# A change to a kernel

A Trainium2 kernel in raw Bass. Each change is traced through the code before it is run; then its result is given, and at the end why.

## The inputs

From the reference program:

~~~python
D_MODEL = 1024
BATCH = 1
SEQ = 256
DEPTH = 2
N_MIXERS = 2
N_DIFF = (DEPTH + 1) // 2
N_RET = DEPTH // 2
DA_HEADS = 8
DA_HEAD_DIM = 64
DA_V_DIM = 2 * DA_HEAD_DIM
Q_BLOCK = 128
RET_HEADS = 4
RET_DK = 256
RET_DV = 512
RET_CHUNK = 128
N_EXPERTS = 64
TOP_K = 8
N_GROUPS = 8
TOPK_GROUPS = 4
EXPERT_FF = 256
SHARED_FF = 256
ROUTED_SCALE = 2.5
DISPATCH_BLOCK = 128
EPS = 1e-6
kernel_name = "hybrid_diffattn_retnet_moe_adaln"
_drawn_inputs = setup_inputs
def setup_inputs(seed: int = 0) -> dict:
    key = jax.random.key(seed)
    ks = jax.random.split(key, 25)
    D, F, SF, E = D_MODEL, EXPERT_FF, SHARED_FF, N_EXPERTS
    nrm = lambda k, shape, s: jax.random.normal(k, shape, jnp.float32) * s
    gain = lambda k, shape: 1.0 + 0.02 * jax.random.normal(k, shape, jnp.float32)
    ret_in = 2 * RET_HEADS * RET_DK + 2 * RET_HEADS * RET_DV
    return {
        "x": nrm(ks[0], (BATCH, SEQ, D), 1.0),
        "c": nrm(ks[1], (BATCH, D), 1.0),
        "norm_mix": gain(ks[2], (DEPTH, D)),
        "norm_ffn": gain(ks[3], (DEPTH, D)),
        "ada_w": nrm(ks[4], (DEPTH, D, 6 * D), 0.5 * D ** -0.5),
        "ada_b": nrm(ks[5], (DEPTH, 6 * D), 0.02),
        "da_w_in": nrm(ks[6], (N_DIFF, D, 6 * DA_HEADS * DA_HEAD_DIM), D ** -0.5),
        "da_w_out": nrm(ks[7], (N_DIFF, DA_HEADS * DA_V_DIM, D), (DA_HEADS * DA_V_DIM) ** -0.5),
        "da_lq1": nrm(ks[8], (N_DIFF, DA_HEAD_DIM), 0.1),
        "da_lk1": nrm(ks[9], (N_DIFF, DA_HEAD_DIM), 0.1),
        "da_lq2": nrm(ks[10], (N_DIFF, DA_HEAD_DIM), 0.1),
        "da_lk2": nrm(ks[11], (N_DIFF, DA_HEAD_DIM), 0.1),
        "da_subln": gain(ks[12], (N_DIFF, DA_V_DIM)),
        "ret_w_in": nrm(ks[13], (N_RET, D, ret_in), D ** -0.5),
        "ret_w_out": nrm(ks[14], (N_RET, RET_HEADS * RET_DV, D), (RET_HEADS * RET_DV) ** -0.5),
        "ret_gn": gain(ks[15], (N_RET, RET_HEADS * RET_DV)),
        "router_w": nrm(ks[16], (DEPTH, D, E), D ** -0.5),
        "router_b": nrm(ks[17], (DEPTH, E), 0.01),
        "exp_w1": nrm(ks[18], (DEPTH, E, D, F), D ** -0.5),
        "exp_w3": nrm(ks[19], (DEPTH, E, D, F), D ** -0.5),
        "exp_w2": nrm(ks[20], (DEPTH, E, F, D), F ** -0.5),
        "sh_w1": nrm(ks[21], (DEPTH, D, SF), D ** -0.5),
        "sh_w3": nrm(ks[22], (DEPTH, D, SF), D ** -0.5),
        "sh_w2": nrm(ks[23], (DEPTH, SF, D), SF ** -0.5),
        "final_norm": gain(ks[24], (D,)),
    }
def setup_inputs(seed=0):
    import zlib
    import numpy as np
    out = dict(_drawn_inputs(seed))
    spreads = {}
    factors = {'da_lk1': 4.382, 'da_lq2': 4.776, 'ret_gn': 6.727, 'final_norm': 2.847}
    for name, (base, spread) in spreads.items():
        noise = np.random.default_rng([zlib.crc32(name.encode()), seed]).standard_normal(out[name].shape)
        drawn = base * np.exp(spread * noise) if base else spread * noise
        out[name] = __import__('jax').numpy.asarray(drawn.astype(out[name].dtype))
    for name, factor in factors.items():
        out[name] = (out[name] * factor).astype(out[name].dtype)
    return out
~~~

## The kernel

This version passes the check below. Parts that the changes do not touch are left out, as marked.

~~~python
import math
from contextlib import ExitStack
import concourse.bass as bass
from concourse import mybir
F32 = mybir.dt.float32
BF16 = mybir.dt.bfloat16
F32R = mybir.dt.float32r
I32 = mybir.dt.int32
ALU = mybir.AluOpType
ACT = mybir.ActivationFunctionType
AX_X = mybir.AxisListType.X
P = 128
EPS = 1e-6
RING = 12
TW = 2048
SLOTS = 64
DA_HEADS, DA_DH = 8, 64
RET_HEADS, RET_DK = 4, 256
GROUPS, TOPG, TOPK = 8, 4, 8
ROUTED_SCALE = 2.5
FAR = 1e30
LATER = [(1, s) for s in range(4)] + [(0, s) for s in range(2, 6)] + [(1, 4), (1, 5)]
AT_PROJ = [2, 5, 8, 11]
AT_ITEM = [1, 3, 6, 9, 12, 15]
# ... lines 25 to 41 left out
def trunk(nc, x, c, norm_mix, norm_ffn, ada_w, ada_b, da_w_in, da_w_out, da_lq1, da_lk1, da_lq2, da_lk2,
          da_subln, ret_w_in, ret_w_out, ret_gn, router_w, router_b, exp_w1, exp_w3, exp_w2,
          sh_w1, sh_w3, sh_w2, final_norm, out):
    _, T, D = x.shape
    TC, KD = T // P, D // P
    E = router_w.shape[2]
    PAIRS = E // 2
    NH = D // 512
    LAM_INIT = 0.8 - 0.6 * math.exp(-0.3 * 0)
    DEPTH = 2
    DA_ITEMS = 2 * DA_HEADS
    order, MOE0 = plan_stream()
    where = {key: n for n, key in enumerate(order) if key[0] != "pad"}
    loads = [sum(1 for m in range(n % RING, n + 1, RING) if order[m][0] != "pad") for n in range(len(order))]
    assert all(MOE0[l] % 2 == 0 for l in range(DEPTH))
    with ExitStack() as ctx:
        def sb(name, shape, dt=F32):
            return ctx.enter_context(nc.sbuf_tensor(name, shape, dt))
        def sb2(name, width):
            with nc.sbuf_tensor(name + "_r", [P, width], F32R) as as_f32r:
                pass
            return sb(name, [P, width]), as_f32r
        def sem(name):
            return ctx.enter_context(nc.semaphore(name))
        ring, ring_r = zip(*(sb2(f"ring{i}", 2 * TW) for i in range(RING // 2)))
        X = sb("X", [P, TC, D])
        HH, HH_r = sb2("HH", 2 * TC * D)
        h = HH[:, 0:TC * D].rearrange("p (c d) -> p c d", c=TC)
        hT_hi = HH_r[:, TC * D:].rearrange("p (k t) -> p k t", k=KD)
        mods, mods_r = sb2("mods", 6 * D)
        gains = mods[:, :].rearrange("p (s d) -> p s d", s=6)
        hT_full = mods[:, 0:2 * D].rearrange("p (k t) -> p k t", k=KD)
        hT_lo = mods_r[:, 0:2 * D].rearrange("p (k t) -> p k t", k=KD)
# ... lines 75 to 82 left out
        before = sb("before", [P, GROUPS, GROUPS])
        mod_T = sb("mod_T", [P, DEPTH, 6, KD])
# ... lines 85 to 100 left out
        banks = [ctx.enter_context(nc.psum_tensor(f"bank{i}", [P, 512], F32)) for i in range(8)]
        mod_dram = nc.dram_tensor("mod_dram", [DEPTH, 6, D], F32, kind="Internal").ap()
# ... lines 103 to 126 left out
        high = {("mix_in", 0): (arena_r[:, 10240:12288], arena_r[:, 6144:8192]),
                ("mix_in", 1): (mods_r[:, 3 * D:5 * D], HH_r[:, 0:2 * D]),
                ("mix_out", 0): (arena_r[:, 4096:6144], arena_r[:, 10240:12288]),
                ("mix_out", 1): (mods_r[:, 3 * D:5 * D], arena_r[:, 8192:10240]),
                ("shared", 0): (arena_r[:, 10240:12288], arena_r[:, 3072:5120]),
                ("shared", 1): (arena_r[:, 10240:12288], arena_r[:, 3072:5120])}
        rw_hi = arena_r[:, 8192:9216].rearrange("p (k m) -> p k m", k=KD)
        rw_lo = arena_r[:, 9216:10240].rearrange("p (k m) -> p k m", k=KD)
# ... lines 135 to 139 left out
        S = arena_r[:, 5120:5376]
# ... lines 141 to 147 left out
        scoreT = arena[:, 6784:7040]
# ... lines 149 to 181 left out
        w_hi, w_lo, w_lo_pool, rw_split, oT_full, oT_hi, oT_split = (
            sem(n) for n in ("w_hi", "w_lo", "w_lo_pool", "rw_split", "oT_full", "oT_hi", "oT_split"))
        rows0_turned, rows_stored = sem("rows0_turned"), sem("rows_stored")
        gate_and_moe_mods, gate1_in, last_gain = sem("gate_and_moe_mods"), sem("gate1_in"), sem("last_gain")
        sumsq, meansq, root, h_ready, h_turned, hT_act, hT_dve, hT_rounded, hT_split = (
            sem(n) for n in ("sumsq", "meansq", "root", "h_ready", "h_turned", "hT_act", "hT_dve", "hT_rounded", "hT_split"))
# ... lines 188 to 197 left out
        scoresT_ready = sem("scoresT_ready")
# ... lines 199 to 201 left out
        U = [{n: sem(f"{n}{l}") for n in (
# ... lines 203 to 208 left out
        written = sem("written")
        def tile_src(key):
            kind, l, i = key
            if kind == "ada":
# ... lines 213 to 221 left out
            return w.rearrange("(p k) n -> p k n", k=KD) if i < 2 else w.rearrange("(p b) n -> p b n", b=2)
        def slot(n):
            return ring[n % RING // 2][:, (n % 2) * TW:(n % 2 + 1) * TW]
        def slot_r(n):
            return ring_r[n % RING // 2][:, (n % 2) * TW:(n % 2 + 1) * TW]
        def tile_in(n):
            return slot(n).rearrange("p (k n) -> p k n", k=KD)
        def tile_out(n):
            return slot(n).rearrange("p (b n) -> p b n", b=2)
        def arrived(eng, n):
            eng.wait_ge(landed[n % RING], 16 * loads[n])
        split = [("mix_in", 0, i) for i in range(12)] + [("mix_out", 0, i) for i in range(4)] + [("shared", 0, i) for i in range(2)]
        split += [("mix_in", 1, i) for i in range(24)] + [("mix_out", 1, i) for i in range(8)] + [("shared", 1, i) for i in range(2)]
        by_pool = [("shared", l, 1) for l in range(DEPTH)]
        by_dve = [key for key in split if key not in by_pool]
        def parts_of(key):
            kind, l, i = key
            hi, lo = high[kind, l][i % 2], slot_r(where[key])
            if kind == "mix_out":
                return [a.rearrange("p (b n) -> p b n", b=2) for a in (hi, lo)]
            return [a.rearrange("p (k n) -> p k n", k=KD) for a in (hi, lo)]
        block = ctx.enter_context(nc.Block())
        @block.sync
        def _(sp):
            def load(n, src):
                out_rows = order[n][0] == "mix_out" or order[n][0:3:2] == ("shared", 2)
                sp.dma_start(tile_out(n) if out_rows else tile_in(n), src).then_inc(landed[n % RING], 16)
            def load_expert(l, t, e):
                n = MOE0[l] + t
                w = (exp_w1, exp_w3, exp_w1, exp_w3, exp_w2, exp_w2)[t % 6][l][bass.ds(e + (0, 0, 1, 1, 0, 1)[t % 6], 1), :, :]
                if t % 6 < 4:
                    sp.dma_start(tile_in(n), w.rearrange("o (p k) n -> p (o k) n", k=KD)).then_inc(landed[n % RING], 16)
                else:
                    sp.dma_start(tile_out(n), w.rearrange("o (p b) n -> p (o b) n", b=2)).then_inc(landed[n % RING], 16)
            units = [sp.alloc_register(f"sp_units{l}") for l in range(DEPTH)]
            def pair_used(l, t, q):
                if t == 0:
                    sp.reg_add(units[l], units[l], sp.value_load(npass[0:1, bass.ds(q, 1)], min_val=1, max_val=4))
                if t in (0, 4):
                    sp.wait_ge(U[l]["up_done" if t == 0 else "down1"], sp.snap(units[l], min_val=1, max_val=128))
# ... lines 262 to 283 left out
        def _(pool):
            steps = [0]
            def step(ins):
                ins.then_inc(pool_step, 1)
                steps[0] += 1
                pool.wait_ge(pool_step, steps[0])
            nc.gpsimd.memset(arena[:, 6912:7680], 0.0).then_inc(rows_zero, 1)
            nc.gpsimd.memset(arena[:, 8192:10240], 0.0).then_inc(rows_zero, 1)
            pool.wait_ge(rows_zero, 2)
            for q in range(4):
# ... lines 294 to 313 left out
            step(nc.gpsimd.affine_select(out=before[:, :, :], in_=before[:, :, :], compare_op=ALU.is_gt, fill=0.0, base=0,
                                         pattern=[[1, GROUPS], [-1, GROUPS]], channel_multiplier=0))
            nc.gpsimd.memset(ret_s[:, :], 0.0).then_inc(pool_consts, 1)
            def store_rows(l, first, at, count):
                pool.wait_ge(rows_ready, at + count)
                for q in range(4):
                    pool.dma_start(mod_dram[l, first:first + count].rearrange("s (q n) -> q s n", q=4)[q:q + 1],
                                   mrow[32 * q:32 * q + 1, at:at + count, :]).then_inc(rows_stored, 16)
            def spread(l, first, count, done):
                for s in range(first, first + count):
                    pool.dma_start(gains[:, s, :], mod_dram[l, s:s + 1, :].broadcast_to([P, D])).then_inc(done, 16)
            def turn_mods(l, first):
                pool.dma_start(mod_T[:, l, first:first + 2, :],
                               mod_dram[l, first:first + 2].rearrange("s (p k) -> p s k", k=KD)
                               ).then_inc(mod_T_in[2 * l + first // 3], 16)
# ... lines 329 to 336 left out
            pool.wait_ge(proj_done, 12)
            nc.gpsimd.memset(HH[:, 2560:3840], 0.0).then_inc(rows_zero, 1)
            store_rows(1, 0, 0, 4)
            store_rows(0, 2, 4, 4)
# ... lines 341 to 343 left out
            spread(0, 2, 4, gate_and_moe_mods)
            store_rows(1, 4, 8, 2)
            pool.wait_ge(rows_stored, 192)
            turn_mods(1, 3)
            pool.wait_ge(x_new, 2)
            spread(1, 2, 1, gate1_in)
            for l in range(DEPTH):
                u = U[l]
                pool.wait_ge(out_done, (4, 12)[l])
                pool.wait_ge(late_consts_in, 16 * 5)
                step(nc.gpsimd.tensor_copy(rw_hi, rw[:, :, :]))
                nc.gpsimd.tensor_tensor(rw_lo, rw[:, :, :], rw_hi, ALU.subtract).then_inc(rw_split, 1)
                key = by_pool[l]
                pool.wait_ge(w_hi, split.index(key) + 1)
                nc.gpsimd.tensor_tensor(slot_r(where[key]), slot(where[key]), high["shared", l][1], ALU.subtract).then_inc(w_lo_pool, 1)
                pool.wait_ge(part_hi, l + 1)
                nc.gpsimd.tensor_tensor(h, h, parts[:, :, 0, :], ALU.subtract).then_inc(rest_ready, 1)
                pool.wait_ge(rest_ready, l + 1)
                pool.wait_ge(part_mid, l + 1)
                nc.gpsimd.tensor_tensor(parts[:, :, 2, :], h, parts[:, :, 1, :], ALU.subtract).then_inc(parts_ready, 1)
                pool.wait_ge(sh_up, l + 1)
                nc.gpsimd.memset(y.bitcast(F32), 0.0).then_inc(u["bank0_read"], 1)
                if l == 1:
                    pool.wait_ge(x_new, 6)
# ... lines 368 to 372 left out
                with pool.Fori(0, PAIRS) as q:
                    n = pool.value_load(npass[0:1, bass.ds(q, 1)], min_val=1, max_val=4)
                    with pool.Fori(0, n) as i:
                        g = pool.snap(unit, min_val=0, max_val=127)
                        pool.wait_ge(u["S_turned"], g + 1)
                        nc.gpsimd.tensor_tensor(rk, rank.rearrange("p e c -> p (e c)")[:, bass.ds(q * 4, 4)],
                                                pass_base.rearrange("p a b -> p (a b)")[:, bass.ds(i * 4, 4)], ALU.add
                                                ).then_inc(u["cols_ready"], 1)
                        pool.wait_ge(u["cols_ready"], g + 1)
                        pool.reg_add(unit, unit, 1)
                        for j in range(2):
                            for tc in range(TC):
                                m = TC * j + tc
                                ins = nc.gpsimd.tensor_scalar(Pg[:, tc, SLOTS * j:SLOTS * (j + 1)], slot_no[:, :],
                                                              rk[:, m:m + 1], None, ALU.is_equal)
                        ins.then_inc(u["onehot_ready"], 1)
                if l == 0:
                    pool.wait_ge(out_done, 12)
                    spread(1, 3, 3, gate_and_moe_mods)
        @block.scalar
        def _(act):
            act.dma_start(cT[:, :], c.rearrange("o (p k) -> p (o k)", k=KD)).then_inc(c_in, 16)
            act.dma_start(X[:, :, :], x[0].rearrange("(c p) d -> p c d", p=P)).then_inc(x_in, 16)
            for i, v in enumerate((da_lq1, da_lk1, da_lq2, da_lk2)):
# ... lines 397 to 400 left out
            def release(k):
                act.sem_inc(tiles_used, k)
            norms = [0]
            def norm_stats():
                n = norms[0]
                for tc in range(TC):
                    if n == 0:
                        act.wait_ge(x_in, 16)
                    else:
                        act.wait_ge(x_new, TC * (n - 1) + tc + 1)
                    nc.scalar.activation(h[:, tc, :], X[:, tc, :], ACT.Square, accum_out=ss[:, tc:tc + 1]
                                         ).then_inc(sumsq, 1)
                act.wait_ge(meansq, n + 1)
                nc.scalar.activation(rs[:, 0:TC], ss[:, 0:TC], ACT.Sqrt).then_inc(root, 1)
                norms[0] += 1
            def evict_hT():
                n = norms[0] - 1
                act.wait_ge(mod_T_in[n], 1 if n == 0 else 16)
                for m in (0, 2):
                    act.wait_ge(h_turned, 4 * n + m + 1)
                    for kk in range(2):
                        k = 2 * m + kk
                        ins = nc.scalar.activation(hT_full[:, k, :], banks[m][:, T * kk:T * kk + T], ACT.Identity,
                                                   scale=mod_T[:, n // 2, 3 * (n % 2) + 1, k:k + 1],
                                                   bias=mod_T[:, n // 2, 3 * (n % 2), k:k + 1])
                    ins.then_inc(hT_act, 1)
                for m in range(4):
                    if m % 2 == 0:
                        act.wait_ge(hT_act, 2 * n + m // 2 + 1)
                    else:
                        act.wait_ge(hT_dve, 2 * n + m // 2 + 1)
                    nc.scalar.copy(hT_hi[:, 2 * m:2 * m + 2, :], hT_full[:, 2 * m:2 * m + 2, :]).then_inc(hT_rounded, 1)
            def round_w(*key):
                if key in split:
                    arrived(act, where[key])
                    nc.scalar.copy(high[key[0:2]][key[2] % 2], slot(where[key])).then_inc(w_hi, 1)
            norm_stats()
            for hd in range(RET_HEADS):
                log_g = math.log1p(-(2.0 ** (-5.0 - hd)))
                act.wait_ge(decay_arg, hd + 1)
                nc.scalar.activation(decay[:, hd, :], decay[:, hd, :], ACT.Exp, scale=log_g).then_inc(decay_exp, 1)
            act.wait_ge(lam_sums, 1)
            nc.scalar.activation(lexp[:, :], lsum[:, :], ACT.Exp).then_inc(lam_exp, 1)
            for s in range(2):
                act.wait_ge(ada_done, s + 1)
                release(4)
            proj = [0]
            def evict_proj(dst, func=None):
                act.wait_ge(proj_done, proj[0] + 1)
                src = banks[3 + proj[0] % 4][:, :].rearrange("p (m t) -> p m t", m=2)
                if func is None:
                    nc.scalar.copy(dst, src).then_inc(proj_out, 1)
                else:
                    nc.scalar.activation(dst, src, func).then_inc(proj_out, 1)
                proj[0] += 1
                release(1)
            def mixer_out(l, tiles):
                for i in range(tiles):
                    act.wait_ge(out_done, (0 if l == 0 else 4) + i + 1)
                    release(1)
                    round_w("mix_out", l, i + 2)
            def moe(l):
                round_w("shared", l, 0)
                norm_stats()
                evict_hT()
                round_w("shared", l, 1)
                act.wait_ge(logits_done, l + 1)
                nc.scalar.activation(scoreT, banks[2][:, 0:T], ACT.Sigmoid).then_inc(scoresT_ready, 1)
                act.wait_ge(h_full, l + 1)
                nc.scalar.copy(parts[:, :, 0, :], h).then_inc(part_hi, 1)
                act.wait_ge(rest_ready, l + 1)
                nc.scalar.copy(parts[:, :, 1, :], h).then_inc(part_mid, 1)
                act.wait_ge(sh_up, l + 1)
                nc.scalar.activation(sg, banks[0][:, :], ACT.Silu).then_inc(sh_silu, 1)
                release(2)
                act.wait_ge(sh_down, l + 1)
                release(MOE0[l] - where["shared", l, 2])
                act.wait_ge(route_ready, l + 1)
                u = U[l]
                unit = act.alloc_register(f"act_unit{l}")
                act.reg_mov(unit, 0)
                with act.Fori(0, PAIRS) as q:
                    n = act.value_load(npass[0:1, bass.ds(q, 1)], min_val=1, max_val=4)
                    with act.Fori(0, n) as i:
                        g = act.snap(unit, min_val=0, max_val=127)
                        act.wait_ge(u["gathered"], g * 2 + 1)
                        nc.scalar.copy(xg[:, 0:4, :], banks[2][:, :].rearrange("p (k n) -> p k n", k=4)).then_inc(u["xg_lo"], 1)
                        act.wait_ge(u["up_done"], g + 1)
                        nc.scalar.activation(sg[:, 0:256], banks[1][:, 0:256], ACT.Silu).then_inc(u["silu_done"], 1)
                        act.wait_ge(u["eh_turned"], g + 1)
                        nc.scalar.copy(ehT, banks[2][:, 0:256].rearrange("p (b n) -> p b n", b=2)).then_inc(u["ehT_ready"], 1)
                        for hf in range(NH):
                            act.wait_ge(u[f"down{hf}"], g + 1)
                            nc.scalar.copy(y[:, 0, 512 * hf:512 * hf + 512], banks[hf][:, :]).then_inc(u["y_hi"], 1)
                        act.reg_add(unit, unit, 1)
            def evict_aT(n):
                act.wait_ge(a_turned, n + 1)
                W = P * (1 + n % 2)
                nc.scalar.copy(da_aT[:, n % 2, 0:1 + n % 2, :], banks[5 + n % 2][:, 0:W].rearrange("p (b q) -> p b q", q=P)
                               ).then_inc(aT_ready, 1)
            def square_o(n):
                act.wait_ge(o_ready, n + 1)
                if n >= 2:
                    act.wait_ge(o_sumsq, n - 1)
                nc.scalar.activation(da_junk[:, n % 2, :], da_o[:, n % 2, n // 2, :], ACT.Square,
                                     accum_out=ss[:, DA_HEADS * (n % 2) + n // 2:DA_HEADS * (n % 2) + n // 2 + 1]
                                     ).then_inc(o_sumsq, 1)
# ... lines 508 to 521 left out
            for i in range(12):
# ... lines 523 to 529 left out
                if i in AT_PROJ:
                    act.wait_ge(ada_done, 2 + AT_PROJ.index(i) + 1)
                    release(4)
            act.wait_ge(rows_zero, 3)
# ... lines 534 to 537 left out
            for n in range(2 * DA_HEADS):
                W = P * (1 + n % 2)
                if n >= 2 and n - 2 in AT_ITEM:
                    act.wait_ge(ada_done, 6 + AT_ITEM.index(n - 2) + 1)
                    release(4)
                act.wait_ge(s_ready, n + 1)
                for m in range(2):
                    nc.scalar.activation(da_s[:, n % 2, m, 0:W], da_s[:, n % 2, m, 0:W], ACT.Exp, scale=0.125,
                                         bias=soft[:, 0, n, m:m + 1], accum_out=soft[:, 1, n, m:m + 1]).then_inc(exp_done, 1)
                if n >= 1:
                    evict_aT(n - 1)
# ... lines 549 to 607 left out
        def _(pe):
            def ada(l, s, bank):
                tiles = [where["ada", l, 4 * s + q] for q in range(4)]
                for n in tiles:
                    arrived(pe, n)
                for k in range(KD):
                    for q in range(4):
                        ins = nc.tensor.matmul(bank[32 * q:32 * q + 32, :],
                                               cb[:, k, :], tile_in(tiles[q])[:, k, :], start=(k == 0), stop=(k == KD - 1))
                ins.then_inc(ada_done, 1)
            norms = [0]
            def turn_h():
                pe.wait_ge(h_ready, TC * (norms[0] + 1))
                for m in range(4):
                    for kk in range(2):
                        for tc in range(TC):
                            ins = nc.tensor.transpose(
                                banks[m][:, T * kk + P * tc:T * kk + P * tc + P],
                                h[:, tc, :].rearrange("t (p k) -> t k p", k=KD)[:, 2 * m + kk, :], ident[:, :])
                    ins.then_inc(h_turned, 1)
                norms[0] += 1
            def hT_there():
                pe.wait_ge(hT_split, 4 * norms[0])
            def product(out, a, b, first, last):
                for i, (x1, x2) in enumerate(((0, 0), (0, 1), (1, 0))):
                    ins = nc.tensor.matmul(out, a[x1], b[x2], start=(first and i == 0), stop=(last and i == 2),
                                           skip_group_check=True)
                return ins
            def w_there(*key):
                if key in by_dve:
                    pe.wait_ge(w_lo, by_dve.index(key) + 1)
                else:
                    pe.wait_ge(w_lo_pool, by_pool.index(key) + 1)
            hTs = (hT_hi, hT_lo)
            proj = [0]
            def project(l, i, token_major):
                w_there("mix_in", l, i)
                if proj[0] >= 4:
                    pe.wait_ge(proj_out, proj[0] - 3)
                bank, ws = banks[3 + proj[0] % 4], parts_of(("mix_in", l, i))
                for m in range(2):
                    for k in range(KD):
                        if token_major:
                            a, b = [x[:, k, P * m:P * m + P] for x in hTs], [w[:, k, :] for w in ws]
                        else:
                            a, b = [w[:, k, P * m:P * m + P] for w in ws], [x[:, k, :] for x in hTs]
                        ins = product(bank[:, 256 * m:256 * m + 256], a, b, k == 0, k == KD - 1)
                ins.then_inc(proj_done, 1)
                proj[0] += 1
            def mix_out(l, tiles, src):
                for i in range(tiles):
                    w_there("mix_out", l, i)
                    ws = parts_of(("mix_out", l, i))
                    pe.wait_ge(oT_split, (i + 1 if l == 0 else 4 + i // 2 + 1))
                    for b in range(2):
                        for tc in range(TC):
                            for hf in range(NH):
                                at = T * (2 * i + b) + P * tc
                                ins = product(banks[4 + NH * tc + hf][:, :], [x[:, at:at + P] for x in src],
                                              [w[:, b, 512 * hf:512 * hf + 512] for w in ws], i == 0 and b == 0,
                                              i == tiles - 1 and b == 1)
                    ins.then_inc(out_done, 1)
            def moe(l):
                turn_h()
                hT_there()
                pe.wait_ge(rw_split, l + 1)
                for k in range(KD):
                    ins = product(banks[2][:, 0:T], (rw_hi[:, k, :], rw_lo[:, k, :]), [x[:, k, :] for x in hTs],
                                  k == 0, k == KD - 1)
                ins.then_inc(logits_done, 1)
                for i in range(2):
                    if i == 0:
                        pe.wait_ge(scoresT_ready, l + 1)
                        for tc in range(TC):
                            ins = nc.tensor.transpose(banks[2][:, T + P * tc:T + P * tc + P], scoreT[:, P * tc:P * tc + P],
                                                      ident[:, :])
                        ins.then_inc(scores_ready, 1)
                    w_there("shared", l, i)
                    ws = [w.rearrange("p k (m b) -> p k b m", b=2) for w in parts_of(("shared", l, i))]
                    for b in range(2):
                        for k in range(KD):
                            ins = product(banks[i][:, 256 * b:256 * b + 256], [w[:, k, b, :] for w in ws],
                                          [x[:, k, :] for x in hTs], k == 0, k == KD - 1)
                ins.then_inc(sh_up, 1)
# ... lines 692 to 700 left out
                w = tile_out(where["shared", l, 2])
# ... lines 702 to 709 left out
                def combine(tc, last=False):
                    for hf in range(NH):
                        for r in range(2):
                            ins = nc.tensor.matmul(banks[4 + NH * tc + hf][:, :], S[:, P * tc:P * tc + P],
                                                   y[:, r, 512 * hf:512 * hf + 512], start=False, stop=(last and r == 1),
                                                   skip_group_check=True)
                    return ins
# ... lines 717 to 725 left out
                        def arrived_now(t):
                            pe.wait_ge(landed[(t0 + t) % RING], it * 16 + 16 * loads[t0 + t])
# ... lines 728 to 797 left out
                                               mrow0[:, s, k:256:KD], ident[:, 32 * q:32 * q + 1], start=True, stop=True)
            ins.then_inc(rows0_turned, 1)
            def later(k):
                if k >= 2:
                    pe.wait_ge(bank_rows_read, k - 1)
                ada(*LATER[k], banks[7 * (1 - k % 2)][:, 0:256])
            hT_there()
            for i in range(12):
                project(0, i, token_major=(i >= 8))
                if i in AT_PROJ:
                    later(AT_PROJ.index(i))
            pe.wait_ge(proj_out, 12)
            def scores(n):
                hd, qb = n // 2, n % 2
                if n >= 2:
                    pe.wait_ge(s_ready, n - 1)
                for m in range(2):
                    ins = nc.tensor.matmul(banks[1 + 2 * (n % 2) + m][:, 0:P * (1 + qb)],
                                           qT[64 * m:64 * m + 64, hd, P * qb:P * qb + P],
                                           kT[64 * m:64 * m + 64, hd, 0:P * (1 + qb)], start=True, stop=True)
                ins.then_inc(scored, 1)
            def turn_a(n):
                pe.wait_ge(a_ready, n + 1)
                if n >= 2:
                    pe.wait_ge(o_ready, n - 1)
                for kb in range(1 + n % 2):
                    ins = nc.tensor.transpose(banks[5 + n % 2][:, P * kb:P * kb + P], da_a[:, n % 2, P * kb:P * kb + P], ident[:, :])
                ins.then_inc(a_turned, 1)
            def attend(n):
                hd, qb = n // 2, n % 2
                pe.wait_ge(aT_ready, n + 1)
                for kb in range(1 + qb):
                    ins = nc.tensor.matmul(banks[5 + n % 2][:, T:T + P], da_aT[:, n % 2, kb, :], da_v[:, kb, P * hd:P * hd + P],
                                           start=(kb == 0), stop=(kb == qb))
                ins.then_inc(pv_done, 1)
            scores(0)
            scores(1)
            for n in range(DA_ITEMS):
# ... lines 836 to 842 left out
                if n in AT_ITEM:
                    later(4 + AT_ITEM.index(n))
            pe.wait_ge(o_normed, 1)
            pe.wait_ge(bank_rows_read, len(LATER))
            for m in range(4):
                for hh in range(2):
                    for tc in range(TC):
                        ins = nc.tensor.transpose(banks[m][:, T * hh + P * tc:T * hh + P * tc + P], da_o[:, tc, 2 * m + hh, :], ident[:, :])
                ins.then_inc(o_turned, 1)
            mix_out(0, 4, (da_oT, oT_lo[0]))
            moe(0)
            turn_h()
            hT_there()
            for i in range(24):
                project(1, i, token_major=(8 <= i < 16))
            pe.wait_ge(proj_out, 36)
            def ret_scores(hd):
                if hd >= 2:
                    pe.wait_ge(s_ready, DA_ITEMS + hd - 1)
                bank = banks[hd % 2]
                for kk in range(2):
                    nc.tensor.matmul(bank[:, 0:T], kT[:, 2 * hd + kk, 0:P], qT[:, 2 * hd + kk, :], start=(kk == 0), stop=(kk == 1))
                for kk in range(2):
                    ins = nc.tensor.matmul(bank[:, T:T + P], kT[:, 2 * hd + kk, P:T], qT[:, 2 * hd + kk, P:T],
                                           start=(kk == 0), stop=(kk == 1))
                ins.then_inc(scored, 1)
            def ret_attend(hd):
                pe.wait_ge(s_ready, DA_ITEMS + hd + 1)
                v = [ret_v[:, jb, 512 * hd:512 * hd + 512] for jb in range(2)]
                if hd >= 1:
                    pe.wait_ge(o_ready, DA_ITEMS + 2 * hd - 1)
                nc.tensor.matmul(banks[5][:, :], ret_s[:, 0:P], v[0], start=True, stop=True).then_inc(pv_done, 1)
                if hd >= 1:
                    pe.wait_ge(o_ready, DA_ITEMS + 2 * hd)
                nc.tensor.matmul(banks[6][:, :], ret_s[:, P:T], v[0], start=True, stop=False)
                nc.tensor.matmul(banks[6][:, :], ret_s[:, T:T + P], v[1], start=False, stop=True).then_inc(pv_done, 1)
# ... lines 879 to 895 left out
        def _(dve):
            steps = [0]
            def step(ins):
                ins.then_inc(dve_step, 1)
                steps[0] += 1
                dve.wait_ge(dve_step, steps[0])
# ... lines 902 to 908 left out
            def norm_root(last=False):
                n = norms[0]
                dve.wait_ge(sumsq, TC * (n + 1))
                nc.vector.tensor_scalar(ss[:, 0:TC], ss[:, 0:TC], 1.0 / D, EPS, ALU.mult, ALU.add).then_inc(meansq, 1)
                dve.wait_ge(root, n + 1)
                step(nc.vector.reciprocal(rs[:, 0:TC], rs[:, 0:TC]))
                if not last:
                    for tc in range(TC):
                        nc.vector.tensor_scalar(h[:, tc, :], X[:, tc, :], rs[:, tc:tc + 1], None, ALU.mult).then_inc(h_ready, 1)
                norms[0] += 1
            def evict_hT():
                n = norms[0] - 1
                dve.wait_ge(mod_T_in[n], 1 if n == 0 else 16)
                for m in (1, 3):
                    dve.wait_ge(h_turned, 4 * n + m + 1)
                    for kk in range(2):
                        k = 2 * m + kk
                        ins = nc.vector.tensor_scalar(hT_full[:, k, :], banks[m][:, T * kk:T * kk + T],
                                                      mod_T[:, n // 2, 3 * (n % 2) + 1, k:k + 1],
                                                      mod_T[:, n // 2, 3 * (n % 2), k:k + 1], ALU.mult, ALU.add)
                    ins.then_inc(hT_dve, 1)
                for m in range(4):
                    dve.wait_ge(hT_rounded, 4 * n + m + 1)
                    nc.vector.tensor_tensor(hT_lo[:, 2 * m:2 * m + 2, :], hT_full[:, 2 * m:2 * m + 2, :],
                                            hT_hi[:, 2 * m:2 * m + 2, :], ALU.subtract).then_inc(hT_split, 1)
            def low_part(*key):
                dve.wait_ge(w_hi, split.index(key) + 1)
                nc.vector.tensor_tensor(slot_r(where[key]), slot(where[key]),
                                        high[key[0:2]][key[2] % 2], ALU.subtract).then_inc(w_lo, 1)
            def update_x(gate, done, at):
                for tc in range(TC):
                    dve.wait_ge(done, at[tc])
                    for hf in range(NH):
                        ins = nc.vector.tensor_tensor(h[:, tc, 512 * hf:512 * hf + 512], banks[4 + NH * tc + hf][:, :],
                                                      gains[:, gate, 512 * hf:512 * hf + 512], ALU.mult)
                    step(ins)
                    ins = nc.vector.tensor_tensor(X[:, tc, :], X[:, tc, :], h[:, tc, :], ALU.add).then_inc(x_new, 1)
            def moe(l):
                norm_root()
                evict_hT()
                low_part("shared", l, 0)
                dve.wait_ge(h_turned, 4 * norms[0])
                dve.wait_ge(gate_and_moe_mods, 64 if l == 0 else 112)
                for tc in range(TC):
# ... lines 953 to 1020 left out
                with dve.Fori(0, PAIRS) as q:
                    n = dve.value_load(npass[0:1, bass.ds(q, 1)], min_val=1, max_val=4)
                    with dve.Fori(0, n):
# ... lines 1024 to 1040 left out
                        for hf in range(NH):
                            dve.wait_ge(u["y_hi"], g * 2 + hf + 1)
                            nc.vector.tensor_tensor(y[:, 1, 512 * hf:512 * hf + 512], banks[hf][:, :],
                                                    y[:, 0, 512 * hf:512 * hf + 512], ALU.subtract
                                                    ).then_inc(u[f"bank{hf}_read"], 1)
                        dve.reg_add(unit, unit, 1)
                update_x(5, routed_done, (2 * l + 1, 2 * l + 2))
# ... lines 1048 to 1083 left out
            def finish_a(n):
                W = P * (1 + n % 2)
                dve.wait_ge(exp_done, 2 * n + 2)
                step(nc.vector.reciprocal(soft[:, 2, n, :], soft[:, 1, n, :]))
                step(nc.vector.tensor_tensor(soft[:, 2, n, 1:2], soft[:, 2, n, 1:2], nlam[:, :], ALU.mult))
                if n >= 2:
                    dve.wait_ge(a_turned, n - 1)
                step(nc.vector.tensor_scalar(da_a[:, n % 2, 0:W], da_s[:, n % 2, 0, 0:W], soft[:, 2, n, 0:1], None, ALU.mult))
                nc.vector.scalar_tensor_tensor(out=da_a[:, n % 2, 0:W], in0=da_s[:, n % 2, 1, 0:W], scalar=soft[:, 2, n, 1:2],
                                               in1=da_a[:, n % 2, 0:W], op0=ALU.mult, op1=ALU.add).then_inc(a_ready, 1)
            def keep_o(n):
                dve.wait_ge(pv_done, n + 1)
                nc.vector.tensor_copy(da_o[:, n % 2, n // 2, :], banks[5 + n % 2][:, T:T + P]).then_inc(o_ready, 1)
            for n in range(DA_ITEMS):
                hd, qb = n // 2, n % 2
                W = P * (1 + qb)
# ... lines 1100 to 1128 left out
            low_part("mix_out", 0, 0)
            low_part("mix_out", 0, 1)
            for m in range(4):
                dve.wait_ge(oT_hi, m + 1)
                nc.vector.tensor_tensor(oT_lo[0][:, 512 * m:512 * m + 512], oT_full_at[0][:, 512 * m:512 * m + 512],
                                        da_oT[:, 512 * m:512 * m + 512], ALU.subtract).then_inc(oT_split, 1)
            low_part("mix_out", 0, 2)
            low_part("mix_out", 0, 3)
            dve.wait_ge(rows_stored, 192)
            dve.wait_ge(gate_and_moe_mods, 64)
            update_x(2, out_done, (4, 4))
            moe(0)
            norm_root()
            evict_hT()
            for i in range(24):
                low_part("mix_in", 1, i)
            dve.wait_ge(decay_ready, 1)
            for hd in range(RET_HEADS):
                dve.wait_ge(scored, DA_ITEMS + hd + 1)
                if hd >= 1:
                    dve.wait_ge(pv_done, DA_ITEMS + 2 * hd)
# ... lines 1150 to 1161 left out
            for ch in range(16):
# ... lines 1163 to 1167 left out
                if ch % 4 == 3:
# ... lines 1169 to 1172 left out
                    nc.vector.tensor_tensor(oT_lo[1][:, 1024 * g:1024 * g + 1024],
                                            oT_full_at[1][:, 1024 * g:1024 * g + 1024], ret_yT[:, 1024 * g:1024 * g + 1024],
                                            ALU.subtract).then_inc(oT_split, 1)
            for i in range(1, 8):
                low_part("mix_out", 1, i)
# ... lines 1178 to 1185 left out
_INS = ["x", "c", "norm_mix", "norm_ffn", "ada_w", "ada_b", "da_w_in", "da_w_out", "da_lq1", "da_lk1", "da_lq2",
        "da_lk2", "da_subln", "ret_w_in", "ret_w_out", "ret_gn", "router_w", "router_b", "exp_w1", "exp_w3",
        "exp_w2", "sh_w1", "sh_w3", "sh_w2", "final_norm"]
_OUTS = [((1, 256, 1024), "float32")]
def kernel(**inputs):
# ... lines 1191 to 1196 left out
    for name in _INS:
        a = _np.ascontiguousarray(inputs[name])
        arrays[f"in_{name}_dram"] = a
        args.append(nc.dram_tensor(f"in_{name}_dram", a.shape, _mybir.dt.from_np(a.dtype), kind="ExternalInput").ap())
    for i, (shape, dtype) in enumerate(_OUTS):
        dt = _mybir.dt.from_np(_np.dtype(dtype))
        args.append(nc.dram_tensor(f"out_{i}_dram", shape, dt, kind="ExternalOutput").ap())
# ... lines 1204 to 1208 left out
~~~

## The check

Each version is built for the chip and then run in the instruction-level simulator with its race detector on. The run must end, and the outputs must be finite and agree with the reference within bounds. A version can fail by a data race, a semaphore race, a deadlock, NaN or inf, wrong values, a read of memory that it has not written, or a refusal by the build. The simulator fills memory that was never written with NaN and refuses most reads of bytes that still belong to an earlier tile.

## Change 1, to the kernel above

~~~diff
--- before.py
+++ after.py
@@ -232,7 +232,7 @@
             eng.wait_ge(landed[n % RING], 16 * loads[n])
         split = [("mix_in", 0, i) for i in range(12)] + [("mix_out", 0, i) for i in range(4)] + [("shared", 0, i) for i in range(2)]
         split += [("mix_in", 1, i) for i in range(24)] + [("mix_out", 1, i) for i in range(8)] + [("shared", 1, i) for i in range(2)]
-        by_pool = [("shared", l, 1) for l in range(DEPTH)]
+        by_pool = [("shared", 0, 1), ("mix_in", 1, 0), ("shared", 1, 1)]
         by_dve = [key for key in split if key not in by_pool]
         def parts_of(key):
             kind, l, i = key
@@ -347,15 +347,17 @@
             turn_mods(1, 3)
             pool.wait_ge(x_new, 2)
             spread(1, 2, 1, gate1_in)
+            def low_part(*key):
+                pool.wait_ge(w_hi, split.index(key) + 1)
+                nc.gpsimd.tensor_tensor(slot_r(where[key]), slot(where[key]), high[key[0:2]][key[2] % 2], ALU.subtract
+                                        ).then_inc(w_lo_pool, 1)
             for l in range(DEPTH):
                 u = U[l]
                 pool.wait_ge(out_done, (4, 12)[l])
                 pool.wait_ge(late_consts_in, 16 * 5)
                 step(nc.gpsimd.tensor_copy(rw_hi, rw[:, :, :]))
                 nc.gpsimd.tensor_tensor(rw_lo, rw[:, :, :], rw_hi, ALU.subtract).then_inc(rw_split, 1)
-                key = by_pool[l]
-                pool.wait_ge(w_hi, split.index(key) + 1)
-                nc.gpsimd.tensor_tensor(slot_r(where[key]), slot(where[key]), high["shared", l][1], ALU.subtract).then_inc(w_lo_pool, 1)
+                low_part("shared", l, 1)
                 pool.wait_ge(part_hi, l + 1)
                 nc.gpsimd.tensor_tensor(h, h, parts[:, :, 0, :], ALU.subtract).then_inc(rest_ready, 1)
                 pool.wait_ge(rest_ready, l + 1)
@@ -387,6 +389,7 @@
                                                               rk[:, m:m + 1], None, ALU.is_equal)
                         ins.then_inc(u["onehot_ready"], 1)
                 if l == 0:
+                    low_part("mix_in", 1, 0)
                     pool.wait_ge(out_done, 12)
                     spread(1, 3, 3, gate_and_moe_mods)
         @block.scalar
@@ -416,16 +419,15 @@
             def evict_hT():
                 n = norms[0] - 1
                 act.wait_ge(mod_T_in[n], 1 if n == 0 else 16)
-                for m in (0, 2):
-                    act.wait_ge(h_turned, 4 * n + m + 1)
-                    for kk in range(2):
-                        k = 2 * m + kk
-                        ins = nc.scalar.activation(hT_full[:, k, :], banks[m][:, T * kk:T * kk + T], ACT.Identity,
-                                                   scale=mod_T[:, n // 2, 3 * (n % 2) + 1, k:k + 1],
-                                                   bias=mod_T[:, n // 2, 3 * (n % 2), k:k + 1])
-                    ins.then_inc(hT_act, 1)
                 for m in range(4):
                     if m % 2 == 0:
+                        act.wait_ge(h_turned, 4 * n + m + 1)
+                        for kk in range(2):
+                            k = 2 * m + kk
+                            ins = nc.scalar.activation(hT_full[:, k, :], banks[m][:, T * kk:T * kk + T], ACT.Identity,
+                                                       scale=mod_T[:, n // 2, 3 * (n % 2) + 1, k:k + 1],
+                                                       bias=mod_T[:, n // 2, 3 * (n % 2), k:k + 1])
+                        ins.then_inc(hT_act, 1)
                         act.wait_ge(hT_act, 2 * n + m // 2 + 1)
                     else:
                         act.wait_ge(hT_dve, 2 * n + m // 2 + 1)
@@ -447,7 +449,7 @@
             proj = [0]
             def evict_proj(dst, func=None):
                 act.wait_ge(proj_done, proj[0] + 1)
-                src = banks[3 + proj[0] % 4][:, :].rearrange("p (m t) -> p m t", m=2)
+                src = banks[3 + (proj[0] + 1) % 4][:, :].rearrange("p (m t) -> p m t", m=2)
                 if func is None:
                     nc.scalar.copy(dst, src).then_inc(proj_out, 1)
                 else:
@@ -465,7 +467,7 @@
                 evict_hT()
                 round_w("shared", l, 1)
                 act.wait_ge(logits_done, l + 1)
-                nc.scalar.activation(scoreT, banks[2][:, 0:T], ACT.Sigmoid).then_inc(scoresT_ready, 1)
+                nc.scalar.activation(scoreT, banks[7][:, 0:T], ACT.Sigmoid).then_inc(scoresT_ready, 1)
                 act.wait_ge(h_full, l + 1)
                 nc.scalar.copy(parts[:, :, 0, :], h).then_inc(part_hi, 1)
                 act.wait_ge(rest_ready, l + 1)
@@ -626,8 +628,9 @@
                                 h[:, tc, :].rearrange("t (p k) -> t k p", k=KD)[:, 2 * m + kk, :], ident[:, :])
                     ins.then_inc(h_turned, 1)
                 norms[0] += 1
-            def hT_there():
-                pe.wait_ge(hT_split, 4 * norms[0])
+            def hT_there(k):
+                if k % 2 == 0:
+                    pe.wait_ge(hT_split, 4 * (norms[0] - 1) + k // 2 + 1)
             def product(out, a, b, first, last):
                 for i, (x1, x2) in enumerate(((0, 0), (0, 1), (1, 0))):
                     ins = nc.tensor.matmul(out, a[x1], b[x2], start=(first and i == 0), stop=(last and i == 2),
@@ -644,9 +647,11 @@
                 w_there("mix_in", l, i)
                 if proj[0] >= 4:
                     pe.wait_ge(proj_out, proj[0] - 3)
-                bank, ws = banks[3 + proj[0] % 4], parts_of(("mix_in", l, i))
+                bank, ws = banks[3 + (proj[0] + 1) % 4], parts_of(("mix_in", l, i))
                 for m in range(2):
                     for k in range(KD):
+                        if i == 0 and m == 0:
+                            hT_there(k)
                         if token_major:
                             a, b = [x[:, k, P * m:P * m + P] for x in hTs], [w[:, k, :] for w in ws]
                         else:
@@ -669,10 +674,10 @@
                     ins.then_inc(out_done, 1)
             def moe(l):
                 turn_h()
-                hT_there()
                 pe.wait_ge(rw_split, l + 1)
                 for k in range(KD):
-                    ins = product(banks[2][:, 0:T], (rw_hi[:, k, :], rw_lo[:, k, :]), [x[:, k, :] for x in hTs],
+                    hT_there(k)
+                    ins = product(banks[7][:, 0:T], (rw_hi[:, k, :], rw_lo[:, k, :]), [x[:, k, :] for x in hTs],
                                   k == 0, k == KD - 1)
                 ins.then_inc(logits_done, 1)
                 for i in range(2):
@@ -801,7 +806,6 @@
                 if k >= 2:
                     pe.wait_ge(bank_rows_read, k - 1)
                 ada(*LATER[k], banks[7 * (1 - k % 2)][:, 0:256])
-            hT_there()
             for i in range(12):
                 project(0, i, token_major=(i >= 8))
                 if i in AT_PROJ:
@@ -852,7 +856,6 @@
             mix_out(0, 4, (da_oT, oT_lo[0]))
             moe(0)
             turn_h()
-            hT_there()
             for i in range(24):
                 project(1, i, token_major=(8 <= i < 16))
             pe.wait_ge(proj_out, 36)
@@ -919,7 +922,7 @@
             def evict_hT():
                 n = norms[0] - 1
                 dve.wait_ge(mod_T_in[n], 1 if n == 0 else 16)
-                for m in (1, 3):
+                for m, low in ((1, (0,)), (3, (1, 2, 3))):
                     dve.wait_ge(h_turned, 4 * n + m + 1)
                     for kk in range(2):
                         k = 2 * m + kk
@@ -927,10 +930,10 @@
                                                       mod_T[:, n // 2, 3 * (n % 2) + 1, k:k + 1],
                                                       mod_T[:, n // 2, 3 * (n % 2), k:k + 1], ALU.mult, ALU.add)
                     ins.then_inc(hT_dve, 1)
-                for m in range(4):
-                    dve.wait_ge(hT_rounded, 4 * n + m + 1)
-                    nc.vector.tensor_tensor(hT_lo[:, 2 * m:2 * m + 2, :], hT_full[:, 2 * m:2 * m + 2, :],
-                                            hT_hi[:, 2 * m:2 * m + 2, :], ALU.subtract).then_inc(hT_split, 1)
+                    for m2 in low:
+                        dve.wait_ge(hT_rounded, 4 * n + m2 + 1)
+                        nc.vector.tensor_tensor(hT_lo[:, 2 * m2:2 * m2 + 2, :], hT_full[:, 2 * m2:2 * m2 + 2, :],
+                                                hT_hi[:, 2 * m2:2 * m2 + 2, :], ALU.subtract).then_inc(hT_split, 1)
             def low_part(*key):
                 dve.wait_ge(w_hi, split.index(key) + 1)
                 nc.vector.tensor_tensor(slot_r(where[key]), slot(where[key]),
@@ -1140,7 +1143,7 @@
             moe(0)
             norm_root()
             evict_hT()
-            for i in range(24):
+            for i in range(1, 24):
                 low_part("mix_in", 1, i)
             dve.wait_ge(decay_ready, 1)
             for hd in range(RET_HEADS):
~~~

### Trace

1. Hunks, in order:
   - `by_pool` gains `("mix_in", 1, 0)` as its middle entry; this alters `by_dve` and the `w_lo` / `w_lo_pool` targets.
   - Pool gets a helper `low_part`, used for `("shared", l, 1)`, and after the layer 0 pair loop for `("mix_in", 1, 0)`. It touches `slot_r`, `high`, `w_hi`, `w_lo_pool`.
   - Scalar `evict_hT`: evictions of m = 0, 2 are folded into the rounding loop (banks 0, 2, `hT_full`, `hT_hi`).
   - `evict_proj` and `project`: the bank becomes `3 + (proj[0] + 1) % 4`.
   - Logits and the Sigmoid move from bank 2 to bank 7.
   - `hT_there(k)` waits per block on `hT_split`; three whole waits are removed and per-k waits are added in `project` and `moe`.
   - Vector `evict_hT`: low block 0 goes between the m = 1 and m = 3 evictions.
   - Vector `mix_in` loop of layer 1 starts at 1.

2. Counts for the split lists. `split` has 12 + 4 + 2 = 18 keys before `("mix_in", 1, 0)`, so its `w_hi` target is 19. Pool increments `w_lo_pool` for shared 0, mix_in 1 0, shared 1, giving 1, 2, 3. PE waits `by_pool.index(key) + 1`, which is 1, 2, 3. On Vector, `by_dve` lacks that key, and `range(1, 24)` lacks the call, so `("mix_in", 1, 1)` is both the next increment and the next index. The counts agree in the printed lines. Any raw count of `w_lo` in an omitted line cannot be checked.

3. Does Pool's new subtraction read or overwrite live bytes? It reads `mods_r[:, 3D:5D]` and the slot, and writes the slot in place as f32r, the same form as `("shared", l, 1)` already uses on Pool. Both operands are SBUF. Its wait `w_hi >= 19` covers the Scalar rounding, which itself follows `arrived(act, ...)`. PE's `w_there` then waits `w_lo_pool >= 2` before reading either part. The next overwrite of those mods bytes is the rounding of tile 2. Its line is left out, but a rounding that respects PE's reading of the high part follows project 0, hence also Pool. Pool's own `spread(1, 3, 3, ...)` waits `out_done >= 12`, which PE raises after project(1, 0), which waited for the subtraction. That DMA is ordered by a semaphore.

4. Can Pool's wait close a cycle? Pool reaches it after all layer 0 units. Scalar's rounding needs the tile and its own place in program order after moe(0). Scalar's `evict_hT` waits on `h_turned` and `hT_dve`, and PE issues `turn_h()` before project(1, 0). Vector's `evict_hT` does not wait for Pool's subtraction. Nothing printed that precedes `w_hi` = 19 needs `w_lo_pool` = 2, so no cycle forms.

5. Interleaving of the two `evict_hT`, n = 0. Scalar m = 0: waits `h_turned` 1, writes `hT_full` k = 0, 1, waits `hT_act` 1, rounds, `hT_rounded` = 1. Vector m = 1: waits `h_turned` 2, writes k = 2, 3, `hT_dve` = 1, then waits `hT_rounded` 1 and makes low block 0. Scalar m = 1 needs `hT_dve` 1, raised before that low block. Scalar m = 2 needs `h_turned` 3 and `hT_act` 2. Vector m = 3 raises `hT_dve` 2, then low blocks 1, 2, 3 wait for 2, 3, 4. Scalar's last rounding needs `hT_dve` 2, which is already raised. For n = 3 the bases are 12, 6 and 6, and the chain is the same. No deadlock.

6. Aliasing: `hT_lo` and `hT_full` share `mods[:, 0:2D]`. Low block 0 overwrites `hT_full` k = 0, 1 only, columns 0 to 511. Scalar has finished reading those when `hT_rounded` is 1. Vector's m = 3 writes columns 1536 to 2047. The in-place overwrite stays inside one block and is closed by `dve.wait_ge(hT_rounded, 4 * n + m2 + 1)`.

7. Is `hT_hi` block 0 now written too early? It lies in the upper half of `HH`, away from `h`. The write follows `h_turned` 4n + 1. The Trainium skill states that MATMULs start and complete in program order, so PE's reads of the older `hT_hi` or attention data have finished by then. Vector's older uses precede `h_ready` on a strict FIFO queue, and PE waited for `h_ready`. The earlier write is ordered.

8. PE's partial waits. `hT_there(k)` with norms = 1: k = 0, 2, 4, 6 gives 1, 2, 3, 4; with norms = 2: 5, 6, 7, 8. Vector raises one per block, blocks in order 0 to 3, and block m holds k = 2m, 2m + 1. In `project` the condition `i == 0 and m == 0` waits through k = 6 before m = 1 and all later tiles; `moe` waits through k = 6 in the logits, so the shared products are covered. In layer 0 the removed wait before the loop is replaced at i = 0.

9. Project banks: proj 0, 1, 2, 3 go to 4, 5, 6, 3; proj 11 goes to 3; proj 12 goes to 4, and Scalar uses the same formula. Proj 12 can run while Vector still reads bank 3 and Scalar bank 2. It writes bank 4, so there is no conflict; there the old order would have hit bank 3. Bank 3 comes at proj 3 and at proj 15, after all four `hT_split` of the norm. Reuse distance is still four, under `proj_out >= proj - 3`. `later` uses banks 7 and 0: bank 0 after i = 5, long after its eviction.

   Is bank 4 free? In layer 1, `update_x(5, ...)` read banks 4 to 7 before `x_new`, which leads to `h_ready` and `hT_split`. In layer 0 the startup banks are left out. The first ada rows lead through `rows0_turned` to `mod_T`, which the evictions wait for.

10. Logits in bank 7. They begin when `hT_split` shows block 0, while banks 2 and 3 may still be read; bank 7 differs from both. Earlier contents: `mix_out` results, read by `update_x` before `x_new`, and layer 0's ada rows, closed by `bank_rows_read >= len(LATER)`. `start=True` at k = 0 clears and overwrites. Scalar reads `banks[7][:, 0:T]` after `logits_done`, raised on the final product. PE waits `scoresT_ready` before the score transposes, so the later use of bank 7 by the shared down product or `combine` comes after that read. The transposes still land in bank 2 columns 256 to 511, after all `hT_split` waits. Omitted moe lines may read bank 2, but the printed producer of those columns is unchanged.

11. Weighing. The riskiest new access is PE's early product while blocks 2 and 3 are still being evicted. It is closed by `pe.wait_ge(hT_split, 4 * (norms[0] - 1) + k // 2 + 1)` together with the moves to banks 4 and 7. The transfer to Pool is closed by `w_lo_pool` 2. What remains is the omitted lines: other evictors of project banks or raw `w_lo` counts. The forecast is that the version passes.

Verdict before the run: it passes the check (chance of passing: 87 in 100).

### Result

The version passed the check.

## Why change 1 passed

A near version failed with a data race:

~~~text
PsumBankConflict: PSUM bank conflict (core 0): PE WRITE(bank2) and the earlier Activation READ(bank2) both use PSUM bank 2, partitions 0-31, and nothing orders them: the earlier instruction is Activation instruction #160 and engine PE is only synchronized with Activation instructions through #157.
Prior Instruction I-1063 : ACT Activation out=[dt.float32@mods_set+1280:[[6144, 128], [1, 256]]] in=[dt.float32@bank2_set+256:[[512, 128], [1, 256]], dt.float32@mod_T_set+29:[[96, 128], [1, 1]], dt.float32@mod_T_set+37:[[96, 128], [1, 1]], 0] func=ActivationFunctionType.Identity  update:S[hT_act]++1
[cut]
~~~

From that version to this one:

~~~diff
--- before.py
+++ after.py
@@ -450,5 +450,5 @@
             def evict_proj(dst, func=None):
                 act.wait_ge(proj_done, proj[0] + 1)
-                src = banks[3 + proj[0] % 4][:, :].rearrange("p (m t) -> p m t", m=2)
+                src = banks[3 + (proj[0] + 1) % 4][:, :].rearrange("p (m t) -> p m t", m=2)
                 if func is None:
                     nc.scalar.copy(dst, src).then_inc(proj_out, 1)
@@ -468,5 +468,5 @@
                 round_w("shared", l, 1)
                 act.wait_ge(logits_done, l + 1)
-                nc.scalar.activation(scoreT, banks[2][:, 0:T], ACT.Sigmoid).then_inc(scoresT_ready, 1)
+                nc.scalar.activation(scoreT, banks[7][:, 0:T], ACT.Sigmoid).then_inc(scoresT_ready, 1)
                 act.wait_ge(h_full, l + 1)
                 nc.scalar.copy(parts[:, :, 0, :], h).then_inc(part_hi, 1)
@@ -648,5 +648,5 @@
                 if proj[0] >= 4:
                     pe.wait_ge(proj_out, proj[0] - 3)
-                bank, ws = banks[3 + proj[0] % 4], parts_of(("mix_in", l, i))
+                bank, ws = banks[3 + (proj[0] + 1) % 4], parts_of(("mix_in", l, i))
                 for m in range(2):
                     for k in range(KD):
@@ -678,5 +678,5 @@
                 for k in range(KD):
                     hT_there(k)
-                    ins = product(banks[2][:, 0:T], (rw_hi[:, k, :], rw_lo[:, k, :]), [x[:, k, :] for x in hTs],
+                    ins = product(banks[7][:, 0:T], (rw_hi[:, k, :], rw_lo[:, k, :]), [x[:, k, :] for x in hTs],
                                   k == 0, k == KD - 1)
                 ins.then_inc(logits_done, 1)
~~~

The weakest place is the logits product, now started block by block. `hT_there(k)` at `k = 0` waits only for the first `hT_split` of that norm. Vector raises it after `hT_rounded` for block 0, which orders PE behind Activation's rounding of block 0 and nothing later. Activation's next instructions are the copy of block 1, then the two evictions of block 2 from `banks[2]`.

The near version wrote the logits to `banks[2][:, 0:T]`, and its message fits: PE was synchronized through #157, the conflicting read was #160, and 157 + 3 is the second eviction. Operand `bank2_set+256` with `mod_T_set+29` and `+37` is k = 5 of layer 0's MoE norm. The PE instruction itself is cut from the message; likely it is the first logits product.

Here product and Sigmoid both use `banks[7][:, 0:T]`, which no `evict_hT` reads. Its older contents are read in `update_x`, ordered before `h_ready`. Before the change, `pe.wait_ge(hT_split, 4 * norms[0])` covered all four blocks, so bank 2 was free.

The rule comes from the message and the Trainium skill's PSUM page: two engines on one bank and quadrant need an order, whatever the columns. On a chip, not run.

The trace in hindsight. The forecast was right. Step 10 decided it: logits "begin when `hT_split` shows block 0, while banks 2 and 3 may still be read; bank 7 differs from both". The near message confirms the bank 2 half. Step 4's place for the rounding of `("mix_in", 1, 0)` on Scalar, step 9's startup path from `rows0_turned` to `mod_T`, and step 10's later use of bank 7 by the shared down product rest on left-out lines. The pass settles for the simulator step 2's doubt about raw `w_lo` counts and step 11's about other evictors of the project banks.

To carry over. When a whole-tensor wait is split into per-block waits, list every PSUM bank and quadrant whose read the old full count ordered and the smaller count does not, and check that no write of the consumer under the smaller count lands in any of them unless something else orders it.
